# A change to a kernel

A Trainium2 kernel in raw Bass. Each change is traced through the code before it is run; then its result is given, and at the end why.

## The inputs

From the reference program:

~~~python
D_MODEL = 1024
BATCH = 1
SEQ = 256
DEPTH = 2
GRID_W = 64
CTX_LEN = 256
ROPE_THETA = 10000.0
NORM_EPS = 1e-6
NEG_INF = -1e30
BLOCK = 128
WINDOW = 128
A_HEADS = 8
A_KV_HEADS = 2
A_HEAD_DIM = 64
B_HEADS = 4
B_QK_DIM = 64
B_V_DIM = 2 * B_QK_DIM
A_Q_W = A_HEADS * A_HEAD_DIM
A_KV_W = A_KV_HEADS * A_HEAD_DIM
B_QK_W = B_HEADS * 2 * B_QK_DIM
B_V_W = B_HEADS * B_V_DIM
AB_Q_W = A_Q_W + B_QK_W
AB_IN_W = AB_Q_W + 2 * A_KV_W + B_QK_W + B_V_W
AB_OUT_W = A_Q_W + B_V_W
C_HEADS = 16
C_Q_LORA = 384
C_KV_LORA = 256
C_NOPE = 64
C_ROPE = 32
C_V = 64
C_IN_W = C_Q_LORA + C_KV_LORA + C_ROPE
C_OUT_W = C_HEADS * C_V
FFN_HIDDEN = ((8 * D_MODEL + 3 * 256 - 1) // (3 * 256)) * 256
N_EVEN = (DEPTH + 1) // 2
N_ODD = DEPTH // 2
F32 = jnp.float32
DEPTH_2 = 1
HGRN_HEADS = 4
HGRN_DK = 128
HGRN_DV = 128
HGRN_WIDTH = HGRN_HEADS * HGRN_DK
HGRN_CHUNK = 64
SGU_GROUPS = 4
SGU_CHUNK = 128
SGU_WIDTH = 512
SGU_GROUP_DIM = SGU_WIDTH // SGU_GROUPS
N_EXPERTS = 16
EXPERT_FF = 2048
def setup_inputs(seed=0):
    out = dict(first_inputs(seed))
    for name, value in second_inputs(seed + 1).items():
        if name != "x":
            out[name + "_2"] = value
    return out
def setup_inputs(seed=0):
    import zlib
    import numpy as np
    out = dict(_drawn_inputs(seed))
    spreads = {}
    factors = {'ab_sink': 8.0,
     'diff_lambda': 2.82,
     'diff_subln_g': 2.972,
     'mla_q_norm_g': 8.0,
     'mla_kv_norm_g': 3.647,
     'ctx_2': 6.524,
     'c_ctx_2': 8.0,
     'ada_b_2': 2.875,
     'norm_mix_w_2': 3.489,
     'norm_ffn_w_2': 3.742,
     'hgrn_lb_logits_2': 8.0,
     'hgrn_norm_w_2': 8.0,
     'sgu_norm_w_2': 6.056,
     'sgu_b_2': 6.521}
    for name, (base, spread) in spreads.items():
        noise = np.random.default_rng([zlib.crc32(name.encode()), seed]).standard_normal(out[name].shape)
        drawn = base * np.exp(spread * noise) if base else spread * noise
        out[name] = jnp.asarray(drawn.astype(out[name].dtype))
    for name, factor in factors.items():
        out[name] = (out[name] * factor).astype(out[name].dtype)
    return out
~~~

## The kernel

This version passes the check below. Parts that the changes do not touch are left out, as marked.

~~~python
import math
from contextlib import ExitStack
import concourse.bass as bass
import numpy as np
from concourse import mybir
ALU = mybir.AluOpType
ACT = mybir.ActivationFunctionType
F32 = mybir.dt.float32
U8 = mybir.dt.uint8
AX_X = mybir.AxisListType.X
P = 128
D = 1024
KD = D // P
TX = 256
# ... lines 15 to 31 left out
NE, EF, CAP = 16, 2048, 32
# ... lines 33 to 36 left out
BANKS = 8
TURN = 7
SMALL = 16 * 2
FT = {}
_at = 0
for _n, _w in (("ident", 128), ("ones", 128), ("eps", 1), ("perm_c", 128), ("cos_c", 256), ("sin_c", 256),
# ... lines 43 to 56 left out
def tables():
# ... lines 58 to 61 left out
    put("ident", np.eye(P, dtype=np.float32))
# ... lines 63 to 110 left out
        self.sem, self.planned = sem, 0
# ... lines 112 to 115 left out
def build(nc, A, tab_f, tab_m, vrows, out):
    es = ExitStack()
    with es:
        def sb(name, shape, dt=F32):
            return es.enter_context(nc.sbuf_tensor(name, shape, dt))
        def sem(name):
            return es.enter_context(nc.semaphore(name))
        ring = sb("ring", [P, SLOTS, SLOT])
        X = sb("X", [P, KD, T2])
        H = sb("H", [P, KD, T2])
        AR = sb("AR", [P, 15360])
        FTAB = sb("FTAB", [P, FT_W])
        MASK = sb("MASK", [P, MASK_W], U8)
        VEC = sb("VEC", [P, 3 * P])
        MOD = sb("MOD", [P, 3, 48, 2])
        AMP = sb("AMP", [P, 3, 2, KD, 2])
        GATE = sb("GATE", [P, 2, 2, KD, 2])
        RS = sb("RS", [P, T2])
        SC = sb("SC", [P, KD, 2, 32])
        ST = sb("ST", [P, 2, 10])
        SINK = sb("SINK", [P, AH])
        LAM = sb("LAM", [P, 8])
        LB = sb("LB", [P, 6, 8])
        SGS = sb("SGS", [P, 16])
        RTR = sb("RTR", [P, 72])
        RWA = sb("RWA", [P, KD, NE])
        LBIAS = sb("LBIAS", [P, 1])
        ps = es.enter_context(nc.psum_tensor("ps", [P, BANKS, 512], F32))
        def ft(name, n=None, p=P):
            o, w = FT[name]
            return FTAB[0:p, o:o + (n or w)]
        def vec(name, i=0, n=1):
            return VEC[:, VT[name] + i:VT[name] + i + n]
        ident, ones = ft("ident"), ft("ones")
        FREED = FTAB[:, FT["perm_ab"][0]:FT["perm_ab"][0] + 1024]
        def ar(off, *dims):
            n = int(np.prod(dims))
            a = AR[:, off:off + n]
            if len(dims) == 1:
                return a
            names = "abc"[:len(dims)]
            return a.rearrange(f"p ({' '.join(names)}) -> p {' '.join(names)}", **dict(zip(names, dims)))
        small_loaded = sem("small_loaded")
        slot_loaded = [sem(f"slot_loaded{i}") for i in range(SLOTS + SPARE)]
        last_loaded = [sem(f"last_loaded{i}") for i in range(4)]
        weights_used = sem("weights_used")
        bank_full = [sem(f"bank_full{i}") for i in range(BANKS)]
        bank_free = [sem(f"bank_free{i}") for i in range(BANKS)]
        out_written = sem("out_written")
        dve_step, act_step = sem("dve_step"), sem("act_step")
        cond_ready = sem("cond_ready")
        fg_ready = sem("fg_ready")
        sums_ready = sem("sums_ready")
        left_ready = sem("left_ready")
        kw_ready = sem("kw_ready")
        diff_ready = sem("diff_ready")
        decay_ready = sem("decay_ready")
        qk_ready = sem("qk_ready")
        svsum_ready = sem("svsum_ready")
        svr_ready = sem("svr_ready")
        sv_ready = sem("sv_ready")
        y_ready = sem("y_ready")
        aff_ready = sem("aff_ready")
        pick_ready = sem("pick_ready")
        ctx_loaded = sem("ctx_loaded")
        late_loaded = sem("late_loaded")
        exp_ready = sem("exp_ready")
# ... lines 183 to 189 stand in the diff
        fin_ready = sem("fin_ready")
        rwa_ready = sem("rwa_ready")
        lin_ready = sem("lin_ready")
        squares_ready = Signal(sem("squares_ready"))
        rstd_ready = Signal(sem("rstd_ready"))
        scaled_ready = Signal(sem("scaled_ready"))
        h_ready = Signal(sem("h_ready"))
        side = ("x", "ctx")
        part_squares = [Signal(sem(f"part_squares_{n}")) for n in side]
        part_sum = [Signal(sem(f"part_sum_{n}")) for n in side]
        part_rstd = [Signal(sem(f"part_rstd_{n}")) for n in side]
        part_scaled = [Signal(sem(f"part_scaled_{n}")) for n in side]
        part_h = [Signal(sem(f"part_h_{n}")) for n in side]
        part_x = [Signal(sem(f"part_x_{n}")) for n in side]
        hid_ready = sem("hid_ready")
        raw_ready = sem("raw_ready")
        roped = Signal(sem("roped"))
        stat_ready = Signal(sem("stat_ready"))
        probs_ready = Signal(sem("probs_ready"))
        o_ready = Signal(sem("o_ready"))
        lat_ready = Signal(sem("lat_ready"))
        logf_ready = Signal(sem("logf_ready"))
        four_ready = Signal(sem("four_ready"))
        blocks_ready = Signal(sem("blocks_ready"))
        silu_ready = Signal(sem("silu_ready"))
        pair_hid = Signal(sem("pair_hid"))
        jobs, job_at = [], {}
        slot_of, after, last_in = [], [], [s - SLOTS for s in range(SLOTS)]
        def job(label, *dmas, spare=None):
            if spare is None:
                s = min(range(SLOTS), key=lambda a: last_in[a])
                after.append(int(last_in[s]))
                last_in[s] = len(jobs)
            else:
                s = SLOTS + spare
                after.append(-1)
            slot_of.append(s)
            job_at[label] = len(jobs)
            jobs.append(dmas)
        SPARE_OF = {("gu", 0, 5 + i): i for i in range(SPARE)}
        SPARE_AT = [[ar(9216 + 2048 * kk, 4, 2, TX) for kk in range(2)], [ar(3072 + 2048 * kk, 4, 2, TX) for kk in range(2)],
                    [a[:, :, TX:T2].rearrange("p (t a) n -> p t a n", t=4) for a in (H, X)]]
        def rows(w, r0, r1, c0, c1):
            k, n = (r1 - r0) // P, c1 - c0
            return (lambda s: ring[:, s, 0:k * n].rearrange("p (k n) -> p k n", k=k),
                    w[r0:r1, c0:c1].rearrange("(k p) n -> p k n", p=P))
        def runs(w, r0, r1):
            k, n = (r1 - r0) // P, w.shape[-1]
            return (lambda s: ring[:, s, 0:k * n].rearrange("p (k n) -> p k n", k=k),
                    w[r0:r1, :].rearrange("(p k) n -> p k n", p=P))
        def ada_jobs(l, which=range(12)):
            w = A["ada_w_2"][0] if l == 2 else A["ada_w"][l]
            for i in which:
                g, k = i // 4, 2 * (i % 4)
                job(("ada", l, i), rows(w, k * P, (k + 2) * P, g * 2048, (g + 1) * 2048))
        def ffn_jobs(l):
            w13, w2 = A["ffn_w13"][l], A["ffn_w2"][l]
            for i in range(KF // 2):
                def dst(half):
                    return lambda s: ring[:, s, :].rearrange("p (k g n) -> p k g n", k=KD, g=2)[:, :, half, :]
                job(("w13", l, i), *((dst(h), w13[:, h * FFN + i * 256:h * FFN + (i + 1) * 256]
                                      .rearrange("(k p) n -> p k n", p=P)) for h in range(2)))
            for n in range(KD):
                job(("w2", l, n), rows(w2, 0, FFN, n * P, (n + 1) * P))
# ... lines 254 to 313 left out
        place, takes = {}, [0] * BANKS
        owed = [0]
        def take(pe, key, fixed=False):
            b = BANKS - 1 if fixed else sum(n for n in takes[:TURN]) % TURN
            use = takes[b]
            takes[b] += 1
            place[key] = (b, use + 1)
            if use:
                pe.wait_ge(bank_free[b], use)
            return b
        def mm(out_, lhsT, rhs, start, stop, full=None):
            m = nc.tensor.matmul(out_, lhsT=lhsT, rhs=rhs, start=start, stop=stop)
            if full is not None:
                m.then_inc(bank_full[full], 1)
            elif owed[0]:
                m.then_inc(weights_used, 1)
                owed[0] -= 1
            return m
# ... lines 332 to 342 left out
        def used():
            owed[0] += 1
            assert owed[0] == 1
        def full_of(eng, key):
            b, use = place[key]
            eng.wait_ge(bank_full[b], use)
            return b
        def freed(eng, key):
            b, use = place[key]
            eng.wait_ge(bank_free[b], use)
        def pe_dense(pe, key, w, col, H_, T, K=KD, M=P, pre=None, between=None):
            b = take(pe, key)
            for k in range(K):
                if pre is not None:
                    pre.ready(pe, k)
                mm(ps[0:M, b, 0:T], w[:, k, col:col + M], H_[:, k, 0:T], k == 0, k == K - 1,
# ... lines 359 to 361 left out
        class Chain:
            def __init__(self, eng, own):
                self.eng, self.own, self.n = eng, own, 0
            def step(self, ins):
                self.n += 1
                ins.then_inc(self.own, 1)
                self.eng.wait_ge(self.own, self.n)
            def mark(self, ins, sig, value):
                s = sig.sem if isinstance(sig, Signal) else sig
                ins.then_inc(s, 1)
                self.eng.wait_ge(s, value)
            def free(self, ins, key):
                b, use = place[key]
                ins.then_inc(bank_free[b], 1)
                self.eng.wait_ge(bank_free[b], use)
        V = nc.vector
        S = nc.scalar
# ... lines 379 to 384 left out
        def pe_vectors(pe):
            pe.wait_ge(small_loaded, SMALL)
            for i in range(3):
                b = take(pe, ("vec", i))
                nc.tensor.transpose(ps[:, b, 0:P], VROW[:, i, :], ident).then_inc(bank_full[b], 1)
# ... lines 390 to 418 left out
        def dve_lam(c):
# ... lines 420 to 422 left out
            c.step(V.tensor_tensor(LB[:, 3, :], LB[:, 1, :], LB[:, 2, :], ALU.add))
            c.step(V.reciprocal(LB[:, 4, :], LB[:, 3, :]))
            c.step(V.tensor_tensor(LB[:, 0, :], LB[:, 1, :], LB[:, 4, :], ALU.mult))
            c.step(V.tensor_scalar(LB[:, 5, :], LB[:, 0, :], -1.0, 1.0, ALU.mult, ALU.add))
        ADA = ar(9728, 3, 512)
        def pe_ada_job(pe, l, n):
            g, i = n // 4, n % 4
            if i == 0:
                take(pe, ("ada", l, g), fixed=True)
            b = place[("ada", l, g)][0]
            w = weights(pe, ("ada", l, n)).rearrange("p (k n) -> p k n", k=2)
            for kk in range(2):
                k = 2 * i + kk
                for j in range(4):
                    mm(ps[32 * j:32 * j + 32, b, :], SC[:, k, l // 2, :], w[:, kk, j * 512:(j + 1) * 512],
                       k == 0, k == 7, b if k == 7 and j == 3 else None)
            used()
        def pe_ada_turn(pe, l, g):
            b = take(pe, ("adaT", l, g))
            freed(pe, ("ada", l, g))
            for i in range(4):
                m = nc.tensor.transpose(ps[:, b, i * P:(i + 1) * P], ADA[:, g, i * P:(i + 1) * P], ident)
# ... lines 445 to 453 left out
        def dve_mods(c, l, lo=0, hi=6):
            n = 8 * (hi - lo)
            bias = vec(f"ada_b{l}", 8 * lo, n).unsqueeze(2).broadcast_to([P, n, 2])
            c.step(V.tensor_tensor(MOD[:, l, 8 * lo:8 * hi, :], MOD[:, l, 8 * lo:8 * hi, :], bias, ALU.add))
            for w in range(2):
                if lo <= 3 * w + 1 < hi:
                    g = vec("norm_g", (l * 4 + 2 * w) * 8, 8) if l < 2 else vec(("norm_mix", "norm_ffn")[w], 0, 8)
                    c.step(V.scalar_tensor_tensor(out=AMP[:, l, w, :, :], in0=MOD[:, l, 24 * w + 8:24 * w + 16, :],
                                                  scalar=1.0, in1=g.unsqueeze(2).broadcast_to([P, 8, 2]),
                                                  op0=ALU.add, op1=ALU.mult))
# ... lines 464 to 490 left out
        def pe_load(pe, name, at, tcs, ready):
            for k in range(KD):
                b = take(pe, (name, k))
                for t in range(tcs):
                    if k == 0:
                        ready(pe, t)
                    m = nc.tensor.transpose(ps[:, b, t * P:(t + 1) * P], at(t, k), ident)
# ... lines 498 to 502 left out
        def act_squares(c, base, chunks, src, sq, wait):
            for k in range(chunks):
                wait(c.eng, k)
                c.mark(S.activation(sq(k), src(k), ACT.Square), squares_ready, base + k + 1)
        def pe_sums(pe, key, chunks, sq, T, wait):
            b = take(pe, key)
            for k in range(chunks):
                wait(pe, k)
                mm(ps[:, b, 0:T], ones, sq(k), k == 0, k == chunks - 1, b if k == chunks - 1 else None)
# ... lines 512 to 548 left out
        class PartPre:
# ... lines 550 to 556 left out
            def act_square(self, c, k):
                c.mark(S.activation(H[:, k, self.t], X[:, k, self.t], ACT.Square), part_squares[self.part], self.sq + k + 1)
# ... lines 559 to 565 left out
            def pe(self, pe):
                b = take(pe, ("sum", self.name))
                pe.wait_ge(part_sum[self.part].sem, self.sum + 1)
                mm(ps[:, b, 0:TX], ones, H[:, 0, self.t], True, True, b)
            def ready(self, pe, k):
                pe.wait_ge(part_h[self.part].sem, self.h + k + 1)
            def dve_fold(self, c, k):
                c.eng.wait_ge(part_squares[self.part].sem, self.sq + k + 1)
                ins = V.tensor_tensor(H[:, 0, self.t], H[:, 0, self.t], H[:, k, self.t], ALU.add)
# ... lines 575 to 582 left out
        class PartPost:
# ... lines 584 to 592 left out
            def act_chunk(self, c, k, last=True):
                b = full_of(c.eng, self.key(k))
                src = ps[:, b, self.t] if k < self.split else ps[:, b, 0:TX]
                c.mark(S.activation(self.SQ(k)[:, self.t], src, ACT.Square), part_squares[self.part], self.sq + k + 1)
                ins = S.activation(self.Y(k)[:, self.t], src, ACT.Copy, scale=GATE[:, self.l, self.w, k, self.part:self.part + 1])
                (c.free(ins, self.key(k)) if last else c.step(ins))
            def act_rs(self, c):
                act_rstd(c, ("sum", (self.name, self.part)), self.rs, D, TX, RS[:, self.t], part_rstd[self.part])
            def pe(self, pe):
                b = take(pe, ("sum", (self.name, self.part)))
                pe.wait_ge(part_sum[self.part].sem, self.sum + 1)
                mm(ps[:, b, 0:TX], ones, self.SQ(0)[:, self.t], True, True, b)
            def dve_fold(self, c, k):
                c.eng.wait_ge(part_squares[self.part].sem, self.sq + k + 1)
                ins = V.tensor_tensor(self.SQ(0)[:, self.t], self.SQ(0)[:, self.t], self.SQ(k)[:, self.t], ALU.add)
                (c.step(ins) if k < KD - 1 else c.mark(ins, part_sum[self.part], self.sum + 1))
            def dve_add(self, c, k):
                freed(c.eng, self.key(k))
                c.step(V.tensor_tensor(self.Y(k)[:, self.t], self.Y(k)[:, self.t], RS[:, self.t], ALU.mult))
                c.mark(V.tensor_tensor(X[:, k, self.t], X[:, k, self.t], self.Y(k)[:, self.t], ALU.add), part_x[self.part],
# ... lines 613 to 636 left out
        class Attention:
# ... lines 638 to 642 left out
            def pe_scores(self, pe, i):
                g = self.groups[i]
                banks = [take(pe, ("s", g.key, m)) for m in range(2)]
                for b, (q, k) in zip(banks, g.maps):
                    mm(ps[:, b, 0:g.nk], q, k, True, True, b)
            def pe_turn(self, pe, i):
                g = self.groups[i]
                for u in range(len(g.vals)):
                    b = take(pe, ("t", g.key, u))
                    pe.wait_ge(probs_ready.sem, self.prob[i] + u + 1)
                    for j in range(g.nk // P):
                        m = nc.tensor.transpose(ps[:, b, j * P:(j + 1) * P], PR[:, i % 2, u, j * P:(j + 1) * P], ident)
                    m.then_inc(bank_full[b], 1)
            def pe_values(self, pe, i):
# ... lines 657 to 661 left out
                for j in range(kc):
                    for u in range(n):
                        mm(ps[u * g.dv:(u + 1) * g.dv, b, 0:P], g.vals[u][j], self.turned(i, u)[:, j // 2, j % 2 * P:(j % 2 + 1) * P],
# ... lines 665 to 678 left out
            def dve_stats(self, c, i):
                g = self.groups[i]
                st = ST[:, i % 2, :]
                for m in range(2):
                    b = full_of(c.eng, ("s", g.key, m))
                    if g.mask is not None:
                        c.step(V.tensor_tensor(ps[:, b, 0:TX], ps[:, b, 0:TX], g.mask, ALU.add))
# ... lines 686 to 694 left out
            def act_exp(self, c, i):
# ... lines 696 to 700 left out
                for m in range(2):
                    b = place[("s", g.key, m)][0]
                    c.free(S.activation(PR[:, i % 2, m, 0:g.nk], ps[:, b, 0:g.nk], ACT.Exp, bias=st[:, 2 + m:3 + m],
                                        scale=g.scale, accum_out=st[:, 6 + m:7 + m]), ("s", g.key, m))
# ... lines 705 to 719 left out
            def dve_probs(self, c, i):
# ... lines 721 to 724 left out
                if g.sink is not None:
                    c.step(V.tensor_tensor(st[:, 6:8], st[:, 6:8], st[:, 8:10], ALU.add))
# ... lines 727 to 731 left out
                else:
                    c.step(V.tensor_tensor(st[:, 5:6], st[:, 5:6], LAM[:, 6:7], ALU.mult))
                    c.step(V.tensor_scalar(p[0], p[0], st[:, 4:5], None, ALU.mult))
                    c.mark(V.scalar_tensor_tensor(out=p[0], in0=p[1], scalar=st[:, 5:6], in1=p[0], op0=ALU.mult, op1=ALU.add),
# ... lines 736 to 754 left out
        class Pairs:
# ... lines 756 to 770 left out
            def pe(self, pe):
                T1, T2, T3, T4 = self.four
                (B11, _), (B21, B22) = ((h[:, :, self.x], h[:, :, self.y]) for h in (self.low, self.high))
                for p, (i, j) in enumerate(self.at):
# ... lines 775 to 778 left out
                    for n, A_, B_ in ((1, A11, B11), (2, A12, B21), (6, S2, T2), (7, S3, T3), (5, S1, T1), (4, A22, T4),
# ... lines 780 to 785 left out
                        for k in range(4):
                            mm(ps[:, b, 0:self.T], A_[:, k, :], B_[:, k, :], k == 0, k == 3, b if k == 3 else None)
# ... lines 788 to 807 left out
            def dve_blocks(self, c, p):
# ... lines 809 to 812 left out
                c.step(V.tensor_tensor(S1, A21, A22, ALU.add))
# ... lines 814 to 824 left out
            def dve(self, c):
                last = len(self.at) - 1
# ... lines 827 to 829 left out
                for p in range(last + 1):
                    v, u, w = self.C[p % 2], self.V[p % 2], self.W
                    y = self.hid_of(p, self.y)
                    if p < last:
# ... lines 834 to 836 left out
                    c.free(V.tensor_tensor(u, v, p6, ALU.add), ("p", 6, self.l, p))
                    p2 = product(p, 2)
                    c.free(V.tensor_tensor(v, v, p2, ALU.add), ("p", 2, self.l, p))
# ... lines 840 to 842 left out
                    c.free(V.tensor_tensor(w, u, p7, ALU.add), ("p", 7, self.l, p))
                    p5 = product(p, 5)
                    c.step(V.tensor_tensor(y, w, p5, ALU.add))
                    c.free(V.tensor_tensor(u, u, p5, ALU.add), ("p", 5, self.l, p))
                    p4 = product(p, 4)
                    c.free(V.tensor_tensor(w, w, p4, ALU.add), ("p", 4, self.l, p))
                    self.dve_gated(c, p, 0, w)
                    p3 = product(p, 3)
                    c.free(V.tensor_tensor(u, u, p3, ALU.add), ("p", 3, self.l, p))
                self.dve_gated(c, last, 1, self.hid_of(last, self.y))
# ... lines 853 to 987 left out
        def pe_ab_in(pe, pre):
            pe.wait_ge(tables_loaded, 16)
            turn = []
            def rotate(cq):
                b = take(pe, ("rot", cq))
                freed(pe, ("qk", cq))
                mm(ps[:, b, 0:TX], ft("perm_ab"), QK[:, cq, 0:TX], True, True, b)
            for jb in range(5):
                n = AB_COLS[jb][1] - AB_COLS[jb][0]
                w = weights(pe, ("ab_in", jb))[:, 0:KD * n].rearrange("p (k n) -> p k n", k=KD)
                for jj, col, cq in AB_CHUNKS:
                    if jj == jb:
# ... lines 1000 to 1003 left out
                        if cq == 4:
                            place[("qk", 5)] = place[("qk", 4)]
                            turn.append(5)
                if jb in (2, 4):
                    for t in range(4):
                        b = take(pe, ("v", jb, t))
                        width, c0 = (P, P) if jb == 2 else (512, 0)
                        for k in range(KD):
                            mm(ps[:, b, 0:width], H[:, k, t * P:(t + 1) * P], w[:, k, c0:c0 + width], k == 0,
# ... lines 1013 to 1034 left out
        def dve_rope(c, i, dst, key, tmp, cos, sin, rows=P):
# ... lines 1036 to 1042 left out
            c.mark(V.tensor_tensor(dst, dst, tmp, ALU.add), roped, i + 1)
# ... lines 1044 to 1113 left out
        def pe_out(pe, name, label, Hf, T, wait):
            wait(pe)
            for i in range(2):
                w = weights(pe, (label, i)).rearrange("p (k n) -> p k n", k=KD)
                for j in range(4):
                    b = take(pe, (name, 4 * i + j))
                    for k in range(KD):
                        mm(ps[:, b, 0:T], w[:, k, j * P:(j + 1) * P], Hf(k), k == 0, k == KD - 1,
# ... lines 1122 to 1124 left out
        def pe_mla_out(pe):
            for n in range(KD):
# ... lines 1127 to 1131 left out
                for k in range(KD):
                    mm(ps[:, b, 0:TX], w[:, k, n % 4 * P:(n % 4 + 1) * P], KM[:, 2 * k, 0:TX], k == 0, k == KD - 1,
# ... lines 1134 to 1214 left out
        def pe_mla_in(pe):
# ... lines 1216 to 1234 left out
            mm(ps[0:CQK, b, 0:TX], ft("perm_c", CQK, CQK), KR[0:CQK, 0:TX], True, True, b)
# ... lines 1236 to 1238 left out
            def rotate(i):
                b = take(pe, ("rotm", i))
                freed(pe, ("qr", i))
                mm(ps[:, b, 0:TX], ft("perm_c"), QR[:, i, :], True, True, b)
            def heads(name, i, w):
                b = take(pe, (name, i))
                for k in range(3):
                    mm(ps[:, b, 0:TX], w[:, k, :], lat(k), k == 0, k == 2, b if k == 2 else None)
# ... lines 1247 to 1259 left out
            for i in range(CH // 2):
                b = take(pe, ("km", i))
                for k in range(2):
                    mm(ps[:, b, :], wk[:, k, i * P:(i + 1) * P], lat_kv(k), k == 0, k == 1, b if k else None)
            for t in range(4):
                for g in range(2):
                    b = take(pe, ("vm", t, g))
                    for k in range(2):
                        x = lat_kv(k)[:, t * P:(t + 1) * P]
                        mm(ps[:, b, :], x, wv[:, k, g * 512:(g + 1) * 512], k == 0, k == 1, b if k else None)
            used()
        def act_mla_in(c):
            def lq(j):
                b = full_of(c.eng, ("lq", j))
                c.step(S.activation(lat(j), ps[:, b, 0:TX], ACT.Copy))
                c.free(S.activation(LSQ[:, j, :], ps[:, b, 0:TX], ACT.Square), ("lq", j))
            def lk(j, part):
                b = full_of(c.eng, ("lk", j, part))
                c.step(S.activation(lat_kv(j)[:, HALF[part]], ps[:, b, 0:TX], ACT.Copy))
                c.free(S.activation(LSQ[:, 3 + 2 * j + part, :], ps[:, b, 0:TX], ACT.Square), ("lk", j, part))
# ... lines 1280 to 1310 left out
        def dve_mla_in(c):
# ... lines 1312 to 1322 left out
            for i in range(4):
# ... lines 1324 to 1327 left out
                for a in range(4):
                    r = slice(ROPE * a, ROPE * a + ROPE)
                    ins = V.tensor_tensor(QM[NOPE:CQK, 4 * i + a, :], QR[r, i, :], tmp[r, :], ALU.add)
# ... lines 1331 to 1357 left out
        def pe_hgrn_in(pe):
# ... lines 1359 to 1373 left out
            for t in range(4):
                b = take(pe, ("v2", t))
                for k in range(KD):
                    mm(ps[:, b, :], H[:, k, t * P:(t + 1) * P], w[:, k, :], k == 0, k == KD - 1, b if k == KD - 1 else None)
# ... lines 1378 to 1411 left out
        def dve_hgrn_in(c):
            for d in range(2):
                for h in range(HH):
# ... lines 1415 to 1417 left out
                    c.mark(V.tensor_scalar(FG[d][:, h, :], FG[d][:, h, :], LB[:, 5, i:i + 1], LB[:, 0, i:i + 1],
                                             ALU.mult, ALU.add), fg_ready, i + 1)
            one = ft("ones", 1).broadcast_to([P, TX])
            for d in range(2):
                for h in range(HH):
                    c.eng.wait_ge(logf_ready.sem, 4 * d + h + 1)
                    c.step(V.tensor_scalar(FG[d][:, h, :], FG[d][:, h, :], -1.0, 1.0, ALU.mult, ALU.add))
                    for half in range(2):
# ... lines 1426 to 1428 left out
                        ins = V.tensor_tensor_scan(v, one, v, 0.0, ALU.mult, ALU.add)
# ... lines 1430 to 1433 left out
        def dve_hgrn_state(c):
# ... lines 1435 to 1439 left out
            c.mark(V.tensor_tensor(KES[1], FG[0][:, :, 0:TX], FG[1][:, :, 0:TX], ALU.add), qk_ready, 1)
# ... lines 1441 to 1445 left out
        def pe_beside(pe, items):
            for name, j, jb, _ in items:
                w = weights(pe, ("in2", jb)).rearrange("p (k n) -> p k n", k=KD)
                if name == "sv":
                    b = take(pe, (name, j))
                    for k in range(KD):
                        mm(ps[:, b, :], H[:, k, j * P:(j + 1) * P], w[:, k, :], k == 0, k == KD - 1,
# ... lines 1453 to 1462 left out
        def pe_hgrn_state(pe):
            for d in range(2):
                pe.wait_ge(kw_ready, d + 1)
                for t in range(2):
                    b = take(pe, ("kwt", d, t))
                    for h in range(HH):
                        m = nc.tensor.transpose(ps[:, b, h * P:(h + 1) * P], (QES[0], KES[0])[d][:, h, t * P:(t + 1) * P], ident)
                    m.then_inc(bank_full[b], 1)
                pe_beside(pe, BESIDE[d:d + 1])
            for d in range(2):
# ... lines 1473 to 1476 left out
                for h in range(HH):
                    for t in range(2):
                        mm(ps[:, b, h * P:(h + 1) * P], BC[d][:, h, TX + t * P:TX + (t + 1) * P],
                           V2[:, 2 + t, h * P:(h + 1) * P], t == 0, t == 1, b if t and h == 3 else None)
        def pe_hgrn_scores(pe):
            pe.wait_ge(qk_ready, 1)
            for jc in range(2):
                b = take(pe, ("diag", jc))
                for h in range(HH):
                    mm(ps[:, b, h * P:(h + 1) * P], KES[1][:, h, jc * P:(jc + 1) * P], Q2[:, h, jc * P:(jc + 1) * P], True, True,
                       b if h == 3 else None)
            for n, s in enumerate(LEV):
                pe_beside(pe, beside(n))
                pe.wait_ge(qk_ready, n + 2)
                for jc in range(2):
                    b = take(pe, ("lev", n, jc))
                    ic = 1 - jc if s == P else jc
                    for h in range(HH):
                        mm(ps[:, b, h * P:(h + 1) * P], KES[n % 2][:, h, jc * P:(jc + 1) * P],
# ... lines 1496 to 1500 left out
            for g in range(2):
                b = take(pe, ("o2", g))
                for a in range(2):
                    h = 2 * g + a
                    o = ps[:, b, a * TX:(a + 1) * TX]
                    for jc in range(2):
                        mm(o, V2[:, jc, h * P:(h + 1) * P], score_t(jc)[:, h, :], jc == 0, False)
                    mm(o, STATE[:, 0, h, :], QES[0][:, h, :], False, False)
                    mm(o, STATE[:, 1, h, :], KES[0][:, h, :], False, True, b if a else None)
# ... lines 1510 to 1588 left out
        def pe_square_sum(pe, k):
            b = place["sum", "pre2f"][0]
            pe.wait_ge(squares_ready.sem, pre2f.sq + k + 1)
            mm(ps[:, b, 0:TX], ones, pre2f.squares(k), k == 0, k == KD - 1, b if k == KD - 1 else None)
        def pe_gates(pe):
# ... lines 1594 to 1607 left out
            for g in range(4):
                m = nc.tensor.transpose(ps[:, b, g * P:(g + 1) * P], WS[:, g, :], ident)
            m.then_inc(bank_full[b], 1)
            b = take(pe, "lbias")
            for k in range(KD):
                mm(ps[0:NE, b, 0:1], RW[:, k, :], MOD[:, 2, 24 + k, 0:1], k == 0, k == KD - 1, b if k == KD - 1 else None)
            freed(pe, "wst")
            for t in range(2):
                pe.wait_ge(sv_ready, t + 1)
                b = take(pe, ("mix", t))
                for g in range(4):
                    mm(ps[:, b, g * P:(g + 1) * P], ft("ones", P, 1), SGB[0:1, g * P:(g + 1) * P], True, False)
                    mm(ps[:, b, g * P:(g + 1) * P], sv(t, g), WST[:, g, :], False, True,
# ... lines 1621 to 1633 left out
            for n in range(KD):
# ... lines 1635 to 1639 left out
                if n == 2:
                    take(pe, ("sum", "pre2f"), fixed=True)
                if n >= 2:
                    pe_square_sum(pe, n - 2)
        def act_gates(c):
            for g in range(2):
                freed(c.eng, ("o2", g))
                c.mark(S.activation(HSQ[:, g, :], O2[:, 2 * g:2 * g + 2, :].rearrange("p a t -> p (a t)"), ACT.Square),
# ... lines 1648 to 1662 left out
        def dve_gates(c):
# ... lines 1664 to 1701 left out
            for n in range(KD):
                b = full_of(c.eng, ("yb", n))
                c.free(V.tensor_tensor(gate(8 + n), gate(8 + n), ps[:, b, 0:TX], ALU.mult), ("yb", n))
                c.mark(V.tensor_tensor(YA[:, n, :], YA[:, n, :], gate(8 + n), ALU.add), y_ready, n + 1)
            for k in range(KD):
                b = full_of(c.eng, ("y2", k))
                c.free(V.scalar_tensor_tensor(out=X[:, k, 0:TX], in0=ps[:, b, 0:TX], scalar=MOD[:, 2, 16 + k, 0:1],
                                              in1=X[:, k, 0:TX], op0=ALU.mult, op1=ALU.add), ("y2", k))
# ... lines 1710 to 1717 left out
        CNT = spent[:, 1344:1352]
# ... lines 1719 to 1721 left out
        FLAT = H[:].rearrange("p k t -> p (k t)")
        XT = FLAT[:, 0:2 * D].rearrange("p (t n) -> p t n", t=2)
        OUT = FLAT[:, 2 * D:4 * D].rearrange("p (t n) -> p t n", t=2)
        LAST_SG, LAST_YE, LAST_GF = (FTAB[:, FT["perm_c"][0] + a * TX:FT["perm_c"][0] + (a + 1) * TX] for a in range(3))
        GFR, FWR = X[:, 0:4, TX:T2], X[:, 4:8, TX:T2]
        AFF, RANK, RST = RTR[:, 0:32], RTR[:, 32:64], RTR[:, 64:72]
        aff3, rank3 = (a.rearrange("p (t e) -> p t e", t=2) for a in (AFF, RANK))
        def pe_xs(pe, g):
            pe.wait_ge(pick_ready, 1 if g == 0 else 2)
            for half in range(2):
                b = take(pe, ("xs", g, half))
                for k in range(4):
                    for t in range(2):
                        mm(ps[:, b, k * P:(k + 1) * P], HTOK[:, t, (2 * half + k // 2) * 256 + k % 2:(2 * half + k // 2 + 1) * 256:2],
# ... lines 1736 to 1741 left out
        def pe_route(pe, pre):
            b = take(pe, "logits")
            pe.wait_ge(rwa_ready, 1)
            for k in range(KD):
# ... lines 1746 to 1748 left out
                mm(ps[0:NE, b, 0:TX], RWA[:, k, :], X[:, k, 0:TX], k == 0, k == KD - 1, b if k == KD - 1 else None)
            def tokens(t, g):
                b = take(pe, ("htok", t, g))
                for k in range(4):
                    m = nc.tensor.transpose(ps[:, b, k * P:(k + 1) * P], H[:, 4 * g + k, t * P:(t + 1) * P], ident)
# ... lines 1754 to 1757 left out
            for t in range(2):
                m = nc.tensor.transpose(ps[:, b, t * NE:(t + 1) * NE], AFT[0:NE, t * P:(t + 1) * P], ident[0:NE, 0:NE])
# ... lines 1760 to 1762 left out
            for t in range(2):
                m = nc.tensor.transpose(ps[0:NE, b, t * P:(t + 1) * P], aff3[:, t, :], ident)
# ... lines 1765 to 1772 left out
            for t in range(2):
                m = nc.tensor.transpose(ps[:, b, t * NE:(t + 1) * NE], HIT[0:NE, t * P:(t + 1) * P], ident[0:NE, 0:NE])
# ... lines 1775 to 1796 left out
        def dve_route(c):
# ... lines 1798 to 1800 left out
            c.mark(V.tensor_scalar(AFT[0:NE, :], AFT[0:NE, :], LBIAS[0:NE, :], None, ALU.add), lin_ready, 1)
            b = full_of(c.eng, "rt")
            logits = ps[:, b, 0:2 * NE].rearrange("p (t e) -> p t e", t=2)
            c.step(V.reduce_max(RST[:, 0:2], logits, axis=AX_X))
            c.free(V.tensor_tensor(aff3, logits, RST[:, 0:2].unsqueeze(2).broadcast_to([P, 2, NE]), ALU.subtract), "rt")
            c.eng.wait_ge(exp_ready, 1)
            c.step(V.reduce_sum(RST[:, 2:4], aff3, axis=AX_X))
            c.step(V.reciprocal(RST[:, 4:6], RST[:, 2:4]))
            c.mark(V.tensor_tensor(aff3, aff3, RST[:, 4:6].unsqueeze(2).broadcast_to([P, 2, NE]), ALU.mult),
# ... lines 1810 to 1816 left out
            for i in range(4):
                c.step(V.max(TOP[0:NE, i, :], src))
                if i < 3:
                    low = TOP[0:NE, i, 7:8]
                    c.step(V.scalar_tensor_tensor(out=hit, in0=aff, scalar=low, in1=one, op0=ALU.is_ge, op1=ALU.mult,
                                                  accum_out=CNT[0:NE, i + 1:i + 2]))
# ... lines 1823 to 1825 left out
            c.step(V.tensor_tensor(at, ft("slot", 8, NE).unsqueeze(1).broadcast_to([NE, 4, 8]),
                                   CNT[0:NE, 0:4].unsqueeze(2).broadcast_to([NE, 4, 8]), ALU.add))
# ... lines 1828 to 1831 left out
            c.step(V.scalar_tensor_tensor(out=over, in0=aff, scalar=least, in1=one, op0=ALU.is_gt, op1=ALU.mult,
                                          accum_out=CNT[0:NE, 5:6]))
            c.step(V.tensor_scalar(CNT[0:NE, 6:7], CNT[0:NE, 5:6], -1.0, float(CAP), ALU.mult, ALU.add))
            c.step(V.tensor_scalar(even, aff, least, None, ALU.is_equal))
            c.step(V.tensor_tensor_scan(left, one, even, 0.0, ALU.mult, ALU.add))
            c.step(V.scalar_tensor_tensor(out=even, in0=left, scalar=CNT[0:NE, 6:7], in1=even, op0=ALU.is_le,
                                          op1=ALU.mult))
            c.step(V.tensor_tensor(over, over, even, ALU.add))
            c.step(V.tensor_tensor_scan(left, one, over, 0.0, ALU.mult, ALU.add))
# ... lines 1841 to 1851 left out
        def pe_aside(pe, e):
            if e == 0:
                for half in range(2):
                    b = take(pe, ("gf", half))
                    pe.wait_ge(amp_ready, half + 1)
                    mm(ps[:, b, :], ones, DIAG[:, 4 * half:4 * half + 4, :].rearrange("p k n -> p (k n)"), True, True, b)
            if 1 <= e <= 3:
                pe_xs(pe, e)
            if e == 2:
                pe.wait_ge(pick_ready, 3)
                for h in range(2):
                    b = take(pe, ("sgt", h))
                    for a in range(2):
                        for t in range(2):
                            g = 2 * h + a
                            m = nc.tensor.transpose(ps[:, b, a * TX + t * P:a * TX + (t + 1) * P],
                                                    PICKG[:, t, g * P:(g + 1) * P], ident)
                    m.then_inc(bank_full[b], 1)
            if e in (1, 3):
                t = e // 2
                for g in range(2):
                    b = take(pe, ("xt", t, g))
                    for k in range(4):
                        m = nc.tensor.transpose(ps[:, b, k * P:(k + 1) * P], X[:, 4 * g + k, t * P:(t + 1) * P], ident)
                    m.then_inc(bank_full[b], 1)
        def act_aside(c, e):
            if 1 <= e <= 3:
                act_xs(c, e)
            if e == 2:
                for h in range(2):
                    b = full_of(c.eng, ("sgt", h))
                    if h:
                        for j in range(4):
                            c.step(S.activation(LAST_SG[32 * j:32 * j + 32, :], ps[96:P, b, TX:T2], ACT.Copy))
                    c.free(S.activation(SGT[:, 2 * h:2 * h + 2, :], ps[:, b, :].rearrange("p (a t) -> p a t", a=2), ACT.Copy),
                           ("sgt", h))
            if e in (1, 3):
                t = e // 2
                for g in range(2):
                    b = full_of(c.eng, ("xt", t, g))
                    c.free(S.activation(XT[:, t, g * 512:(g + 1) * 512], ps[:, b, :], ACT.Copy), ("xt", t, g))
        def dve_gated_picks(c):
            for t in range(2):
                p3 = PICK[:, t, :].rearrange("p (e s) -> p e s", e=NE)
                g3 = PICKG[:, t, :].rearrange("p (e s) -> p e s", e=NE)
                ins = V.tensor_tensor(g3, p3, aff3[:, t, :].unsqueeze(2).broadcast_to([P, NE, CAP]), ALU.mult)
                (c.mark(ins, pick_ready, 3) if t else c.step(ins))
        def dve_first_expert(c):
            for half in range(2):
                ins = V.tensor_tensor(DIAG[:, 4 * half:4 * half + 4, :], ident.unsqueeze(1).broadcast_to([P, 4, P]),
                                      MOD[:, 2, 40 + 4 * half:44 + 4 * half, 0:1].broadcast_to([P, 4, P]), ALU.mult)
                c.mark(ins, amp_ready, half + 1)
            for half in range(2):
                b = full_of(c.eng, ("gf", half))
                c.free(V.tensor_copy(GFR[:, 2 * half:2 * half + 2, :], ps[:, b, :].rearrange("p (a n) -> p a n", a=2)),
                       ("gf", half))
            for j in range(4):
                r = slice(32 * j, 32 * j + 32)
                c.step(V.tensor_copy(LAST_GF[r, :], GFR[r, j, :]))
        COMBINE = (4, 8, 12, 15)
        def pe_combine(pe, g):
            n = COMBINE[g]
            freed(pe, ("ye", n - 1))
            r = slice(0, 32 * (n - 4 * g))
            for t in range(2):
                for h in range(2):
                    b = take(pe, ("comb", g, t, h))
                    mm(ps[:, b, :], SGT[r, g, t * P:(t + 1) * P], YE[r, g, h * 512:(h + 1) * 512], True, True, b)
        def dve_combine(c, g):
            for t in range(2):
                for h in range(2):
# ... lines 1923 to 1928 stand in the diff
                    b = take(pe, (name, e))
                    if half == 0:
                        for h in range(2):
                            freed(pe, ("xs", e // 4, h))
                    for i in range(4):
                        w = gate_up(pe, e, 4 * half + i)
                        for kk in range(2):
                            k = 2 * i + kk
                            for t in range(4):
                                mm(ps[32 * t:32 * t + 32, b, :], XS[e // 4][:, k, e % 4 * CAP:(e % 4 + 1) * CAP],
                                   w(kk, t), k == 0, k == 7, b if k == 7 and t == 3 else None)
                        used()
                if 1 <= e <= 3:
                    pe_aside(pe, e)
                elif e in COMBINE:
                    pe_combine(pe, COMBINE.index(e))
                b = take(pe, ("ht", e))
                freed(pe, ("hu", e))
                for i in range(4):
                    m = nc.tensor.transpose(ps[:, b, i * P:(i + 1) * P], HS[:, i::4], ident)
# ... lines 1949 to 1954 stand in the diff
                    w = w.rearrange("p (k n) -> p k n", k=4)
                    for cc in range(4):
                        if last:
                            pe.wait_ge(last_loaded[cc], 16)
                        for t in range(4):
                            mm(ps[32 * t:32 * t + 32, b, 0:TX], HT[:, cc, 32 * i:32 * i + 32],
                               w[:, cc, t * TX:(t + 1) * TX], i + cc == 0, i + cc == 6,
                               b if i + cc == 6 and t == 3 else None)
                    if e + 1 < NE or i < 3:
                        used()
                if e == 0:
                    pe_aside(pe, e)
# ... lines 1967 to 1975 stand in the diff
                if e:
                    full_of(c.eng, ("ht", e - 1))
                c.free(S.activation(GT, ps[:, b, :], ACT.Silu), ("hg", e))
                if 1 <= e <= 3:
                    act_aside(c, e)
                b = full_of(c.eng, ("ht", e))
                if e:
                    full_of(c.eng, ("ye", e - 1))
                c.free(S.activation(HT.rearrange("p a b -> p (a b)"), ps[:, b, :], ACT.Copy), ("ht", e))
        def dve_experts(c):
            for e in range(NE):
                freed(c.eng, ("hg", e))
                b = full_of(c.eng, ("hu", e))
                if e:
                    full_of(c.eng, ("ht", e - 1))
                c.free(V.tensor_tensor(HS, GT, ps[:, b, :], ALU.mult), ("hu", e))
                if e == 0:
                    dve_first_expert(c)
                elif e == 1:
                    dve_gated_picks(c)
                elif e in COMBINE:
                    if e == COMBINE[0]:
                        for t in range(2):
                            for g in range(2):
                                freed(c.eng, ("xt", t, g))
                    dve_combine(c, COMBINE.index(e))
                b = full_of(c.eng, ("ye", e))
                if e == NE - 1:
                    c.free(V.tensor_tensor(LAST_YE, ps[:, b, 0:TX], LAST_GF, ALU.mult), ("ye", e))
                    continue
                g, q = e // 4, e % 4
                for t in range(4):
                    ins = V.tensor_tensor(YE[32 * q:32 * q + 32, g, t * TX:(t + 1) * TX], ps[32 * t:32 * t + 32, b, 0:TX],
                                          GFR[32 * t:32 * t + 32, t, :], ALU.mult)
                    if t < 3:
                        c.step(ins)
                    else:
# ... lines 2013 to 2038 stand in the diff
        sub_sq, sub_rs, sub_o = squares_ready.plan(4), rstd_ready.plan(4), o_ready.plan(4)
        attn0 = Attention(ab_groups, lambda i, u: AB_TURNED[i % 2][:, u, :, :], pe_ab_beside, act_subln, dve_ab_beside)
        y_at = [ar(0, KD, T2), ar(4096, KD, T2)]
        post0a = [PartPost("y0", 0, 0, p, lambda k: y_at[0][:, k, :], lambda k: y_at[1][:, k, :]) for p in range(2)]
        pre0f = [PartPre("pre0f", 0, 1, p) for p in range(2)]
        yf = ar(11264, KD, T2)
        def block_sums(at):
            return [[ar(at + 1536 * q + 512 * a, 4, P) for a in range(3)] for q in range(2)]
        pairs0 = Pairs(0, 2, TX, H, HID, block_sums(12288),
                       [ring[:, held_slot, 1024 * a:1024 * (a + 1)].rearrange("p (k t) -> p k t", k=4) for a in range(4)],
                       [RS[:, q * TX:(q + 1) * TX] for q in range(2)],
                       [FREED[:, q * TX:(q + 1) * TX] for q in range(2)], FREED[:, 2 * TX:3 * TX])
        post0f = [PartPost(("ffn", 0), 0, 1, p, lambda k: yf[:, k, :], lambda k: H[:, k, :], SPLIT) for p in range(2)]
        pre1a = [PartPre("pre1a", 1, 0, p) for p in range(2)]
        lat_rs, krope, qrope = rstd_ready.plan(2), roped.plan(1), roped.plan(4)
        attn1 = Attention(mla_groups, mla_turned)
        y1 = [ar(8192, KD, TX), ar(10240, KD, TX)]
        pre2a = [None, PartPre("pre2a", 2, 0, 1)]
        post1a = PartPost("y1", 1, 0, 0, lambda k: y1[0][:, k, :], lambda k: y1[1][:, k, :])
        pre1f = PartPre("pre1f", 1, 1, 0)
        yg = ar(5632, KD, TX)
        pairs1 = Pairs(1, 1, P, H[:, :, HALF[0]], HID1, block_sums(8192), [ar(13312 + 512 * a, 4, P) for a in range(4)],
                       [FREED[:, q * P:(q + 1) * P] for q in range(2)], [FREED[:, q * P:(q + 1) * P] for q in (2, 3)], FREED[:, 4 * P:5 * P])
        post1f = PartPost(("ffn", 1), 1, 1, 0, lambda k: yg[:, k, :], lambda k: H[:, k, :])
        pre2a[0] = PartPre("pre2a", 2, 0, 0)
        h_sq, h_rs, og_o = squares_ready.plan(2), rstd_ready.plan(2), o_ready.plan(4)
        pre2f = Pre("pre2f", 2, 1, 1)
        fin_rs = rstd_ready.plan(2)
        C2A = FREED
        C2B, C2C = FTAB[:, FT["perm_c"][0]:FT["perm_c"][0] + 640], RS[:, 0:384]
        def ctx2_at(t, k):
            if t == 0:
                return C2A[:, k * P:(k + 1) * P]
            return C2B[:, k * P:(k + 1) * P] if k < 5 else C2C[:, (k - 5) * P:(k - 4) * P]
        XIN = ar(0, 4, D)
        VROW = ar(4096, 3, P)
        LV = ar(4480, 4, 64)
        MASKF = ar(4736, MASK_W)
        block = es.enter_context(nc.Block())
        @block.tensor
        def _(pe):
            pe_vectors(pe)
            pe_load(pe, "x0", lambda t, k: XIN[:, t, k * P:(k + 1) * P], 4, lambda e, t: e.wait_ge(x_loaded, 32))
            pre0a.pe(pe)
            pe_adaln0(pe)
            pe_ab_in(pe, pre0a)
            pe.wait_ge(roped.sem, rope_base + len(ROPED))
            for t in range(4):
                freed(pe, ("v", 4, t))
            attn0.pe(pe)
            for i in range(48, 51):
                pe_ada_beside(pe, i)
            for qc in range(4):
                freed(pe, ("o", ("a", AH - 2, qc)))
            pe.wait_ge(o_ready.sem, sub_o + 4)
            pe_ab_out(pe)
            pe_ffn0(pe)
            pe_mla_in(pe)
            pe.wait_ge(roped.sem, qrope + 4)
            for i in range(CH // 2):
                freed(pe, ("qn", i))
                freed(pe, ("km", i))
            for t in range(4):
                for g in range(2):
# ... lines 2103 to 2115 left out
        def _(sp):
# ... lines 2117 to 2134 left out
            for t in range(2):
                sp.wait_ge(fin_ready, t + 1)
                sp.dma_start(out[0, t * P:(t + 1) * P, :], OUT[:, t, :]).then_inc(out_written, 16)
# ... lines 2138 to 2239 left out
~~~

## The check

Each version is built for the chip and then run in the instruction-level simulator with its race detector on. The run must end, and the outputs must be finite and agree with the reference within bounds. A version can fail by a data race, a semaphore race, a deadlock, NaN or inf, wrong values, a read of memory that it has not written, or a refusal by the build. The simulator fills memory that was never written with NaN and refuses most reads of bytes that still belong to an earlier tile.

## Change 1, to the kernel above

~~~diff
--- before.py
+++ after.py
@@ -183,7 +183,7 @@
         sel_ready = sem("sel_ready")
         amp_ready = sem("amp_ready")
         fw_loaded = sem("fw_loaded")
-        square_ready = sem("square_ready")
+        rows_ready = sem("rows_ready")
         side_loaded = sem("side_loaded")
         gates_ready = sem("gates_ready")
         x_loaded = sem("x_loaded")
@@ -1923,6 +1923,17 @@
                     b = full_of(c.eng, ("comb", g, t, h))
                     xt = XT[:, t, h * 512:(h + 1) * 512]
                     c.free(V.tensor_tensor(xt, xt, ps[:, b, :], ALU.add), ("comb", g, t, h))
+        LAST_B = 0
+        def pe_rows(pe):
+            for t in range(2):
+                for h in range(2):
+                    freed(pe, ("comb", len(COMBINE) - 1, t, h))
+            take(pe, "unused")
+            for j in range(4):
+                assert take(pe, ("last", j)) == LAST_B + j
+                mm(ps[:, LAST_B + j, :], ident, XT[:, :, j * TX:(j + 1) * TX], True, False)
+        def rows_at(t):
+            return ps[:, LAST_B:LAST_B + 4, t * TX:(t + 1) * TX]
         def pe_experts(pe):
             for e in range(NE):
                 for half, name in enumerate(("hg", "hu")):
@@ -1949,6 +1960,8 @@
                 m.then_inc(bank_full[b], 1)
                 freed(pe, ("ht", e))
                 b = take(pe, ("ye", e))
+                if e == NE - 1:
+                    pe_rows(pe)
                 for i in range(4):
                     last = (e, i) == (NE - 1, 3)
                     w = ring[:, slot_of[job_at["dn", e, i]], :] if last else weights(pe, ("dn", e, i))
@@ -1967,9 +1980,10 @@
             freed(pe, ("ye", NE - 1))
             for t in range(2):
                 for j in range(4):
-                    b = take(pe, ("last", t, j))
                     r = slice(32 * j, 32 * j + 32)
-                    mm(ps[:, b, 0:TX], LAST_SG[r, t * P:(t + 1) * P], LAST_YE[r, :], True, True, b)
+                    m = nc.tensor.matmul(ps[:, LAST_B + j, t * TX:(t + 1) * TX], lhsT=LAST_SG[r, t * P:(t + 1) * P],
+                                         rhs=LAST_YE[r, :], start=False, stop=t == 1)
+                m.then_inc(rows_ready, 1)
         def act_experts(c):
             for e in range(NE):
                 b = full_of(c.eng, ("hg", e))
@@ -2013,26 +2027,16 @@
                         c.free(ins, ("ye", e))
         def act_final(c):
             for t in range(2):
-                if t == 0:
-                    freed(c.eng, ("last", 0, 3))
-                    c.step(S.activation(OUT[:, 0, :], XT[:, 0, :], ACT.Square, accum_out=RST[:, 0:1]))
-                else:
-                    c.eng.wait_ge(square_ready, 1)
+                c.eng.wait_ge(rows_ready, t + 1)
+                c.step(S.activation(OUT[:, t, :].rearrange("p (a n) -> p a n", a=4), rows_at(t), ACT.Square,
+                                    accum_out=RST[:, t:t + 1]))
                 c.step(S.activation(RST[:, 2 + t:3 + t], RST[:, t:t + 1], ACT.Ln, scale=1.0 / D, bias=ft("eps")))
                 c.mark(S.activation(RST[:, 4 + t:5 + t], RST[:, 2 + t:3 + t], ACT.Exp, scale=-0.5), rstd_ready, fin_rs + t + 1)
         def dve_final(c):
-            for t in range(2):
-                for j in range(4):
-                    b = full_of(c.eng, ("last", t, j))
-                    xt = XT[:, t, j * TX:(j + 1) * TX]
-                    c.free(V.tensor_tensor(xt, xt, ps[:, b, 0:TX], ALU.add), ("last", t, j))
-            c.mark(V.scalar_tensor_tensor(out=OUT[:, 1, :], in0=XT[:, 1, :], scalar=1.0, in1=XT[:, 1, :], op0=ALU.mult,
-                                          op1=ALU.mult, accum_out=RST[:, 1:2]), square_ready, 1)
             c.eng.wait_ge(fw_loaded, 16)
             for t in range(2):
                 c.eng.wait_ge(rstd_ready.sem, fin_rs + t + 1)
-                c.mark(V.scalar_tensor_tensor(out=OUT[:, t, :].rearrange("p (a n) -> p a n", a=4),
-                                              in0=XT[:, t, :].rearrange("p (a n) -> p a n", a=4),
+                c.mark(V.scalar_tensor_tensor(out=OUT[:, t, :].rearrange("p (a n) -> p a n", a=4), in0=rows_at(t),
                                               scalar=RST[:, 4 + t:5 + t], in1=FWR, op0=ALU.mult, op1=ALU.mult),
                        fin_ready, t + 1)
         pre0a = Pre("pre0a", 0, 0, 2)
~~~

### Trace

1. The diff, hunk by hunk.
- Hunk 1: semaphore `square_ready` becomes `rows_ready`.
- Hunk 2: adds `LAST_B = 0`, `pe_rows` (four `freed` waits, `take(pe, "unused")`, four takes, four matmuls `ident` × `XT` into banks 0 to 3) and `rows_at(t)`, banks 0 to 3, columns `t*256:(t+1)*256`.
- Hunk 3: `pe_rows(pe)` is called at e = 15, after `take(pe, ("ye", e))`.
- Hunk 4: the eight final matmuls lose their takes and accumulate into banks 0 to 3; `rows_ready` +1 per t.
- Hunk 5: `act_final` waits on `rows_ready` and squares `rows_at(t)`; `dve_final` loses its adds and its square and reads `rows_at(t)`.

2. The assert `take(pe, ("last", j)) == LAST_B + j`. Banks rotate as `sum(takes[:7]) % 7`. It needs ye15 on bank 5, "unused" on bank 6, then banks 0, 1, 2, 3. The absolute count of takes depends on lines left out and cannot be formed. Relative to ye15 = 5, the order hg15, hu15, comb(3) × 4, ht15, ye15 gives banks 5, 6, 0, 1, 2, 3, 4, 5.

3. Waits in the new takes. Each does `pe.wait_ge(bank_free[b], use)`. "unused" on bank 6 waits for hu15, freed by `c.free(V.tensor_tensor(HS, GT, ...), ("hu", e))`. Banks 0 to 3 wait for the comb(3) tiles, freed in `dve_combine`, which the vector engine runs at e = 15 before `full_of(c.eng, ("ye", e))`. Those need only the comb matmuls, already issued. No cycle forms. "unused" is never freed, but no printed take follows it.

4. The seed operands. `XT[:, :, j*256:(j+1)*256]` is [128, 2, 256] fp32 in SBUF, 512 moving elements; the output `ps[:, j, :]` is 512 fp32, one bank. Column `t*256 + n` of bank j gets `XT[:, t, j*256 + n]`, which is the layout `rows_at(t)` reads as (a = j, n). The last writes of `XT` are the comb(3) adds, and `freed(pe, ("comb", 3, t, h))` for all four waits on their completion. That read is ordered.

5. Accumulation. The seed has `start=True` over 128 partitions and all 512 columns, so it clears and then sets every bit of the bank. The Trainium skill, page "PSUM — Partial Sum Buffer", states that `first_mm` clears bits only in the bank holding the output. The dn matmuls between seed and tail write bank 5 and leave banks 0 to 3 alone. The tail matmuls, `start=False`, with output [128, 256] and K = 32, add onto the seed. The sum equals the old `xt + ps`. Each j is a different row tile (partitions 32j) and goes to its own bank j, so no two row tiles share a bank; t = 0 and t = 1 in bank j use the same row tile.

6. `owed` and `weights_used`. At `pe_rows`, `owed[0]` was set by `used()` after the last hu15 job and paid by a later `mm` without `full`. The comb matmuls all pass `b` as `full`, so they do not pay it, and the ht transposes bypass `mm`. The first seed matmul therefore carries the increment, where before the first dn matmul did. It still follows the hu matmuls in order, and the count is unchanged. The tail used `full=b` before and now bypasses `mm`; no `used()` follows (15, 3), so `owed` stands as in the old code there.

7. Tail inputs. `freed(pe, ("ye", 15))` stays, so `LAST_YE` is written first. `LAST_SG` was written at e = 2 by the scalar engine, ahead of the free of ("sgt", 1). Both reads are covered.

8. `rows_ready`. The increment sits on the j = 3 matmul of each t, values 1 then 2. The Trainium skill, page "TensorE: Matmul & The Clock Gate", states that matmuls start and end in program order, so value 1 covers the seed and four t = 0 matmuls. One engine increments in order and the scalar engine waits for 1, then 2. No semaphore race shows.

9. Does the t = 0 square meet the t = 1 matmuls? The tensor engine runs `for t in range(2)` with no wait between t = 0 and t = 1. After `rows_ready` = 1:
- tensor engine writes `ps[:, j, 256:512]`, j = 0 to 3, all 128 partitions;
- scalar engine passes `wait_ge(rows_ready, 1)` and reads `ps[:, 0:4, 0:256]`, all 128 partitions.
The columns are disjoint, the banks and quadrants are the same. The PSUM page states that two engines in one bank × quadrant collide even on disjoint columns, and that guarding goes by bank, not by address. The scalar wait for 2 comes only at t = 1, and the tensor engine waits on nothing from the scalar engine. In the old code each (t, j) had its own bank with `full_of` and `c.free`; those waits are removed. Nothing orders this pair, on any schedule. It is also a read of banks whose `stop` comes only at t = 1.

10. A second pair. `dve_final` at t = 0 waits `rstd_ready >= fin_rs + 1`, then reads `ps[:, 0:4, 0:256]`. The scalar engine, right after that mark, waits `rows_ready >= 2` and reads `ps[:, 0:4, 256:512]`. It does not wait on `fin_ready`. A scalar read and a vector read share banks 0 to 3, unordered; the same page counts read against read. The vector read at t = 0 also has no chain to the t = 1 matmuls, since `rstd_ready` at `fin_rs + 1` implies only `rows_ready >= 1`.

11. Remaining places. `OUT[:, t, :]` is written by the square, then by the vector engine after `rstd_ready`, which follows the `c.step` of the square. `RST[:, t]` is written by `accum_out` and stepped before `Ln`. Old uses of `RST[:, 0:6]` in `dve_route` lie far upstream. The vector instruction has one PSUM tensor input, and `FWR` stays behind `fw_loaded`. The output DMA waits on `fin_ready`.

12. Weighing. The assert cannot be evaluated from the printed lines and no printed operand is illegal. Values, counts and SBUF accesses close. The first fault is step 9: an unordered tensor write and scalar read in banks 0 to 3, followed by the pairs of step 10. The bytes are disjoint, so it is a bank conflict, not a byte overlap. The forecast is a data race.

Verdict before the run: it fails with a data race (chance of passing: 17 in 100).

### Result

The version failed with a data race.

~~~text
PsumBankConflict: PSUM bank conflict (core 0): Activation READ(ps) and the earlier PE WRITE(ps) both use PSUM bank 0, partitions 0-31, and nothing orders them: the earlier instruction is PE instruction #6149 and engine Activation is only synchronized with PE instructions through #6148.
Prior Instruction I-7935 :  PE Matmult out=[dt.float32@ps_set+256:[[4096, 128], [1, 256]]] in=[dt.float32@FTAB_set+513:[[2081, 32], [1, 256]], dt.float32@FTAB_set+385:[[2081, 32], [1, 128]]] start_tensor_calc=False stop_tensor_calc=True tile_size=(32, 128) tile_position=(0, 0) 
Current Instruction I-11090 : ACT Activation wait:S[rows_ready]>=1 out=[dt.float32@H_set+2048:[[4096, 128], [1, 1024]], dt.float32@RTR_set+64:[[72, 128], [1, 1]]] in=[dt.float32@ps_set:[[4096, 128], [512, 4], [1, 256]], 0, 1, 0] func=ActivationFunctionType.Square  update:S[act_step]++1
~~~

## Trying a fix

Step 9 found it: PE #6149 is the t = 1, j = 0 matmul, writing `ps` bank 0 from column 256, while the t = 0 Square waits only for `rows_ready` >= 1, which covers #6148. The repair must also order the reads of step 10.

~~~diff
--- before.py
+++ after.py
@@ -2028,7 +2028,8 @@
         def act_final(c):
             for t in range(2):
-                c.eng.wait_ge(rows_ready, t + 1)
+                c.eng.wait_ge(rows_ready, 2)
                 c.step(S.activation(OUT[:, t, :].rearrange("p (a n) -> p a n", a=4), rows_at(t), ACT.Square,
                                     accum_out=RST[:, t:t + 1]))
+            for t in range(2):
                 c.step(S.activation(RST[:, 2 + t:3 + t], RST[:, t:t + 1], ACT.Ln, scale=1.0 / D, bias=ft("eps")))
                 c.mark(S.activation(RST[:, 4 + t:5 + t], RST[:, 2 + t:3 + t], ACT.Exp, scale=-0.5), rstd_ready, fin_rs + t + 1)
~~~

Waiting for 2 puts all eight tail matmuls before either square. Both squares then finish through `c.step` before the first `rstd_ready` mark, so the vector reads follow every tensor write and scalar read of banks 0 to 3. Counts stay the same and no engine waits backwards. The remaining risk is a hidden fault in the seeded accumulation, where only the t = 1 matmuls carry `stop=True`. A pass is expected. Chance of passing: 87 in 100.

The patched version passed the check.

The pass confirms that waiting for `rows_ready` 2 and finishing both squares before the first `rstd_ready` mark orders banks 0 to 3; the patched version was not run on a chip. The patch cures the fault and keeps the seeded accumulation. It gives up the overlap of the t = 0 square and the t = 0 vector output with the t = 1 matmuls, and that of the t = 0 vector output with the t = 1 square. No run tested the longer wait or the split loop alone.

## Why change 1 failed

The rule comes from the Trainium skill, page "PSUM — Partial Sum Buffer": two engines may not be in one bank × quadrant at once, even on disjoint columns. The message agrees. On a chip, an overlap in time raises `PSUM_COLLISION` and the reader mostly gets wrong data (not run).

The kernel before the change guarded every tail bank with `full_of`, `c.free` and the wait in `take`.

The trace in hindsight. Step 9 decided it and named the reported pair. One phrase there is false: "each (t, j) had its own bank". With `TURN = 7`, eight takes after bank 5 give 6, 0, 1, 2, 3, 4, 5, 6, so (0, 0) and (1, 3) shared bank 6, separated by the `bank_free` wait in `take`. Step 3's "no printed take follows it" is also false: the four `take(pe, ("last", j))` calls follow "unused"; none returns to bank 6, so its conclusion stands. Step 2 rested on left-out lines; the build went through, so the assert held and ye15 sits on bank 5. Step 10's pairs were never reported, since the run stopped at the first conflict; the patched version orders them, because both squares end before the first `rstd_ready` mark. Step 9's remark on `stop` is not the reported cause: the message names a bank conflict. The PSUM page says only that hardware allows a synchronised read inside a group.

To carry over. When two results are packed into column halves of the same PSUM banks and one half is signalled ready early, check whether another engine reads it while matmuls or a third engine still use the other half. Order accesses by bank × quadrant, not by address.
